# Two-layer sequence trunk: SSD with forgetting attention, then gated convolution

A Trainium2 kernel in Tile, and a series of changes to it. Each change is traced through the code, then its result is given.

Weights stream from DRAM through `wr` tiles as jobs; `wsplit` makes a high float32r part of each and, unless `lo_ahead` has already stored it, the low one, and `mm3` sums three products in PSUM to recover fp32 accuracy. TensorE runs in code order under `manual_schedule`, while the other engines are ordered by the scheduler from tile dependencies and priorities. In the first layer, `Steps` interleaves the SSD and attention steps with projection jobs, releasing each step once its needs are done and a modelled delay has passed. Most SBUF work shares tag `t`, weight pairs and attention parts share tag `q`, and all matmul outputs share eight PSUM banks. The second layer projects and gates values, applies a 31-tap convolution and a layer norm, and projects back to the residual.

## The inputs

The reference program's inputs, by name, type and shape:

~~~text
x: float32 [1, 512, 1024]
e_norm_pre: float32 [1, 1024]
e_w_in: float32 [1, 1024, 7200]
e_conv_w: float32 [1, 4, 2048]
e_conv_b: float32 [1, 2048]
e_dt_bias: float32 [1, 16]
e_a_log: float32 [1, 16]
e_d_skip: float32 [1, 16]
e_fgate_b: float32 [1, 16]
e_ssd_norm: float32 [1, 1024]
e_w_out: float32 [1, 2048, 1024]
e_norm_post: float32 [1, 1024]
o_norm_pre: float32 [1, 1024]
o_w_in: float32 [1, 1024, 6144]
o_conv_w: float32 [1, 31, 2048]
o_conv_b: float32 [1, 2048]
o_ln_g: float32 [1, 2048]
o_ln_b: float32 [1, 2048]
o_w_out: float32 [1, 2048, 1024]
o_norm_post: float32 [1, 1024]
~~~

## The kernel

This version passes the check below. Parts that the changes do not touch are left out, as marked.

~~~python
from contextlib import ExitStack
import concourse.bass as bass
import concourse.tile as tile
from concourse import mybir
from concourse.masks import make_identity
from concourse._compat import with_exitstack
F32 = mybir.dt.float32
F32R = mybir.dt.float32r
BF16 = mybir.dt.bfloat16
AF = mybir.ActivationFunctionType
ALU = mybir.AluOpType
AX = mybir.AxisListType
P = 128
S = 512
D = 1024
NB = S // P
KT = D // P
EPS = 1e-6
NEG = -1e30
C_Z = 0
C_ZF = 1024
C_XS = 2048
C_B = 3072
C_C = 3584
C_DT = 4096
C_Q = 4112
C_K = 5136
C_V = 6160
C_F = 7184
@with_exitstack
def trunk(
    ctx: ExitStack,
    tc: tile.TileContext,
    x, e_norm_pre, e_w_in, e_conv_w, e_conv_b, e_dt_bias, e_a_log, e_d_skip, e_fgate_b,
    e_ssd_norm, e_w_out, e_norm_post, o_norm_pre, o_w_in, o_conv_w, o_conv_b, o_ln_g, o_ln_b,
    o_w_out, o_norm_post, out,
):
    nc = tc.nc
    V, G, A, T = nc.vector, nc.gpsimd, nc.scalar, nc.tensor
    x, out = x[0], out[0]
    e_w_in, e_w_out, o_w_in, o_w_out = e_w_in[0], e_w_out[0], o_w_in[0], o_w_out[0]
    cp = ctx.enter_context(tc.tile_pool(name="const", bufs=1))
    rp = ctx.enter_context(tc.tile_pool(name="raw", bufs=3))
    ep = ctx.enter_context(tc.tile_pool(name="early", bufs=3))
    eh = ctx.enter_context(tc.tile_pool(name="earlyh", bufs=1))
    qp = ctx.enter_context(tc.tile_pool(name="q", bufs=7))
    tp = ctx.enter_context(tc.tile_pool(name="t", bufs=54))
    hp = ctx.enter_context(tc.tile_pool(name="spill", bufs=8, space=bass.MemoryType.DRAM))
    lop = ctx.enter_context(tc.tile_pool(name="los", bufs=64, space=bass.MemoryType.DRAM))
    sp = ctx.enter_context(tc.tile_pool(name="small", bufs=8))
    pp = ctx.enter_context(tc.tile_pool(name="psum", bufs=8, space=bass.MemoryType.PSUM))
    ctx.enter_context(tc.manual_schedule(engines={mybir.EngineType.PE}))
    HP = 601
    LA = 6
    LB = 5
    LC = 3
    NZ = [1,2]
    GLO = [3, 11]
    uid = [0]
    def nm(s):
        uid[0] += 1
        return f"{s}_{uid[0]}"
    def t2(s, dt=F32):
        return tp.tile([P, S], dt, tag="t", name=nm(s))
    def q8(s, shape, dt=F32R):
        return qp.tile([P] + shape, dt, tag="q", name=nm(s))
    def bank(s):
        return pp.tile([P, S], F32, tag="b", name=nm(s))
    def col(s, n=1, dt=F32, parts=P):
        return sp.tile([parts, n], dt, tag=f"c{n}", name=nm(s))
    def f32(t):
        return t.bitcast(F32)
    last_table = [None]
    def act(*a, **kw):
        if last_table[0] is None:
            i = A.activation(*a, **kw)
        else:
            with tc.issue_after(last_table[0]):
                i = A.activation(*a, **kw)
        last_table[0] = i.ins
        return i
    now = [0.0]
    def mm(o, l, r, start, stop):
        T.matmul(o, l, r, start=start, stop=stop, skip_group_check=True)
        now[0] += max(o.shape[-1] / 2400 + 0.014, 0.11)
    def tr(o, i, e):
        T.transpose(o, i, e)
        now[0] += 0.09
    def mm3(o, lh, ll, rh, rl, start, stop):
        mm(o, lh, rh, start, False)
        mm(o, lh, rl, False, False)
        mm(o, ll, rh, False, stop)
    def tok(b):
        return slice(b * P, (b + 1) * P)
    def split(hi, lo, src, hi_eng, lo_eng):
        hi_eng(hi, src)
        lo_eng.tensor_tensor(lo, src, f32(hi), ALU.subtract)
    def hilo(src, n=S, eng=None, s="hl", cast=None):
        h, l = t2(s + "h", F32R)[:, :n], t2(s + "l", F32R)[:, :n]
        split(h, l, src, cast or A.copy, eng or V)
        return h, l
    def load2(src, eng):
        ts = [t2("x") for _ in range(2)]
        for i in range(2):
            eng.dma_start(ts[i], src[:, i * S : (i + 1) * S])
        return ts
    def spill(t, s):
        d = hp.tile([P, S], F32, tag="h", name=nm(s))
        nc.sync.dma_start(d, t)
        return d
    def unspill(d, s):
        t = t2(s)
        nc.sync.dma_start(t, d)
        return t
    last_load, last_cast = [None], [None]
    evacs = []
    def evacuated(i):
        evacs.append((state["run"], i.ins))
    def cast(hi, src):
        done = [i for n, i in evacs if n <= state["split"] - 3]
        if done:
            with tc.issue_after(done[-1]):
                last_cast[0] = A.copy(hi, src).ins
        else:
            last_cast[0] = A.copy(hi, src).ins
    def wload(w, r0, nk, c0, n):
        raw = rp.tile([P, 1024], F32, tag="wr", name=nm("wr"))
        last_load[0] = nc.sync.dma_start(raw[:, : nk * n].rearrange("p (k f) -> p k f", k=nk),
                                         w[r0 : r0 + nk * P, c0 : c0 + n].rearrange("(k p) f -> p k f", p=P)).ins
        return raw
    def wtiles(small):
        if small:
            return [[t2("ws", F32R) for _ in range(2)] for _ in range(2)]
        q = q8("w", [2, 1024])
        return [[q[:, 0, :]], [q[:, 1, :]]]
    def lo_load(hl, lo):
        n = 1024 // len(hl[1])
        for i, t in enumerate(hl[1]):
            nc.sync.dma_start(f32(t), lo[:, i * n : (i + 1) * n])
    def wsplit(j):
        _, _, nk, _, n = j.spec
        hl = j.hl if j.lo is not None else wtiles(j.small)
        w = 1024 // len(hl[0])
        for i in range(len(hl[0])):
            src = j.raw[:, i * w : (i + 1) * w]
            if j.lo is not None:
                cast(hl[0][i], src)
            else:
                cast(hl[0][i], src)
                for c in range(0, w, S if j.eng is G else w):
                    sl = slice(c, c + (S if j.eng is G else w))
                    j.eng.tensor_tensor(hl[1][i][:, sl], src[:, sl], f32(hl[0][i])[:, sl], ALU.subtract)
        m = w // n
        return [lambda k, t=t: t[k // m][:, k % m * n : (k % m + 1) * n] for t in hl]
    def lo_ahead(js):
        def load(j):
            w, r0, nk, c0, n = j.spec
            t = ep.tile([P, 1024], F32, tag="e", name=nm("pre"))
            with tc.issue_after(last_load[0]):
                nc.sync.dma_start(t.rearrange("p (k f) -> p k f", k=nk),
                                  w[r0 : r0 + nk * P, c0 : c0 + n].rearrange("(k p) f -> p k f", p=P))
            return t
        def sub(t):
            h = eh.tile([P, 1024], F32R, tag="eh", name=nm("prh"))
            for i in range(2):
                sl = slice(i * S, i * S + S)
                with tc.issue_after(last_cast[0]):
                    A.copy(h[:, sl], t[:, sl])
                V.tensor_tensor(t.bitcast(F32R)[:, sl], t[:, sl], f32(h)[:, sl], ALU.subtract)
        def store(j, t):
            j.lo = lop.tile([P, 1024], F32, tag="lo", name=nm("lo"))
            nc.sync.dma_start(j.lo, t)
        loaded = []
        for i in range(len(js) + 2):
            if i > 1:
                sub(loaded[i - 2])
            if i > 2:
                store(js[i - 3], loaded[i - 3])
            if i < len(js):
                loaded.append(load(js[i]))
            yield
        store(js[-1], loaded[-1])
    jobs = []
    state = dict(loaded=0, split=0, run=0)
    ahead = {}
    class Job:
        def __init__(self, w, r0, nk, c0, n, run, eng=None):
            self.spec, self.run, self.make = (w, r0, nk, c0, n), run, None if w is not None else eng
            self.lo = None
            jobs.append(self)
            self.eng = eng or (V if len(jobs) % 2 else G)
            self.small = False
            if w is not None and eng is V and len(jobs) % 16 in GLO:
                self.eng = G
    def load_to(n):
        while state["loaded"] < min(n, len(jobs)):
            j = jobs[state["loaded"]]
            state["loaded"] += 1
            if j.make:
                continue
            j.raw = wload(*j.spec)
            if j.lo is not None:
                j.hl = wtiles(j.small)
                lo_load(j.hl, j.lo)
    def split_to(n):
        while state["split"] < min(n, len(jobs)):
            load_to(state["split"] + 1)
            j = jobs[state["split"]]
            with tc.high_priority(offset=100):
                j.w = j.make() if j.make else wsplit(j)
            state["split"] += 1
        load_to(n + 2)
    def chunks():
        i = state["run"]
        split_to(i + 1)
        first = True
        for _ in jobs[i].run(*jobs[i].w):
            if first:
                split_to(i + 1 + ahead.get(i, 2))
                first = False
            yield
        state["run"] = i + 1
    early = iter(())
    done = {}
    class Steps:
        def __init__(self):
            self.todo = []
            self.credit = 0.0
            self.until = 0
        def add(self, name, fn, *needs, pe=True):
            self.todo.append((name, fn, needs, pe))
        def at(self, s):
            if any(n not in done for n, _ in s[2]):
                return None
            return max([0.0] + [done[n] + d for n, d in s[2]])
        def go(self, s):
            self.todo.remove(s)
            s[1]()
            done[s[0]] = now[0]
        def step(self):
            while True:
                s = next((s for s in self.todo if self.at(s) is not None and self.at(s) <= now[0]), None)
                if s is None:
                    return False
                self.go(s)
                if s[3]:
                    return True
        def others(self):
            while True:
                s = next((s for s in self.todo if not s[3] and self.at(s) is not None and self.at(s) <= now[0]), None)
                if s is None:
                    return
                self.go(s)
        def chunk(self):
            self.others()
            left = 8 * (self.until - state["run"])
            self.credit += sum(s[3] for s in self.todo) / max(left, 8)
            while self.credit >= 1.0:
                self.credit = self.credit - 1.0 if self.step() else 0.99
                if self.credit == 0.99:
                    break
        def rest(self):
            while self.todo:
                if not self.step():
                    s = min((s for s in self.todo if self.at(s) is not None), key=self.at)
                    now[0] = max(now[0], self.at(s))
    def run(n, after=None):
        for _ in range(n):
            for c, _ in enumerate(chunks()):
                if after is not None:
                    after()
                i = state["run"]
                if 5 <= i < 13 or 26 <= i:
                    if (8 * i + c) % (16 if i >= JO else 7 if i >= 26 else 8) == 0:
                        next(early, None)
    mark = {}
    def rstd_of(ss, n):
        v = col("var", ss.shape[-1])
        V.tensor_scalar(v, ss, 1.0 / n, EPS, ALU.mult, ALU.add)
        r = col("rstd", ss.shape[-1])
        mark["rstd"] = G.tensor_tensor(r, v, mhalf.to_broadcast([P, ss.shape[-1]]), ALU.pow).ins
        return r
    def sumsq(src, dst=None):
        ss = col("ss") if dst is None else dst
        n = src.shape[-1]
        junk = t2("junk") if n <= S else q8("junk", [D], F32)
        mark["sq"] = A.activation(junk[:, :n], src, AF.Square, accum_out=ss).ins
        return ss
    def scaled(dst, xs):
        s2 = col("s2", 2)
        for i, t in enumerate(xs):
            sumsq(t, s2[:, i : i + 1])
        if len(xs) == 2:
            V.tensor_tensor(s2[:, 0:1], s2[:, 0:1], s2[:, 1:2], ALU.add)
        r = rstd_of(s2[:, 0:1], D)
        for t, u in zip(xs, dst):
            mark["scale"] = V.tensor_scalar(u, t, r, None, ALU.mult).ins
    def to_uT(uh, ul, half, us, g0, rows_first=False):
        def transposes(kp, b):
            for j in range(2):
                k = 2 * kp + j
                tr(pbs[kp][:, j * 256 + b * P : j * 256 + (b + 1) * P],
                   us[b][k // 4][:, k % 4 * P : (k % 4 + 1) * P], ident)
        pbs = {}
        if rows_first:
            for kp in range(KT // 2):
                pbs[kp] = bank("uT")
                transposes(kp, 0)
        for kp in range(KT // 2):
            if not rows_first:
                pbs[kp] = bank("uT")
                transposes(kp, 0)
            transposes(kp, 1)
            pb = pbs[kp]
            for j in range(2):
                k = 2 * kp + j
                sl = slice(half * 256, half * 256 + 256)
                src = pb[:, j * 256 : (j + 1) * 256]
                g = g0[:, k : k + 1]
                i = A.activation(uh[k][:, sl], src, AF.Copy, scale=g)
                if state["run"]:
                    evacuated(i)
            for j in range(2):
                k = 2 * kp + j
                src = pb[:, j * 256 : (j + 1) * 256]
                g = g0[:, k : k + 1]
                V.scalar_tensor_tensor(ul[k][:, sl], src, g, f32(uh[k])[:, sl], ALU.mult, ALU.subtract)
    xq = [q8("x", [2, D], F32) for _ in range(2)]
    xb = [xq[b // 2][:, b % 2, :] for b in range(NB)]
    v1 = cp.tile([88, P], F32, name="v1")
    v2 = cp.tile([64, P], F32, name="v2")
# ... lines 332 to 336 left out
    ident = cp.tile([P, P], F32, name="ident")
    make_identity(nc, ident)
    mhalf = cp.tile([P, 1], F32, name="mhalf")
    G.memset(mhalf, -0.5)
    A.activation(col("warm"), mhalf, AF.Square)
    ones = cp.tile([P, P], F32, name="ones")
    G.memset(ones, 1.0)
    mrow = t2("mrow")[:, :P]
    G.memset(mrow, 0.0)
    G.affine_select(out=mrow, in_=mrow, compare_op=ALU.is_ge, fill=NEG, base=0,
                    pattern=[[-1, P]], channel_multiplier=1)
    maskT = cp.tile([P, P], F32, name="maskT")
    G.memset(maskT, 0.0)
    G.affine_select(out=maskT, in_=maskT, compare_op=ALU.is_ge, fill=NEG, base=0,
                    pattern=[[1, P]], channel_multiplier=-1)
    identb = cp.tile([P, P], BF16, name="identb")
    V.tensor_copy(identb, ident)
    maskq = cp.tile([P, P], BF16, name="maskq")
    V.tensor_copy(maskq, mrow)
    raw = t2("wdt")
    G.memset(raw[:, : KT * 48], 0.0)
    keep, stk = t2("keep")[:48, :], t2("stk")
    G.memset(keep, 1.0)
    G.memset(keep[0:16, :].rearrange("p (c l) -> p c l", l=P)[:, :, 0:1], 0.0)
    G.memset(stk, 0.0)
    r3 = raw[:, : KT * 48].rearrange("p (k f) -> p k f", k=KT)
    c0 = cp.tile([P, 8], F32, name="c0")
    pb = bank("pv")
    tr(pb[:, :8], v1[0:8, :], ident[:8, :8])
    V.tensor_copy(c0, pb[:, :8])
    ROWS = [(e_conv_b[0], 16), (e_ssd_norm[0], 8), (o_norm_pre[0], 8),
            (o_conv_b[0], 16), (o_ln_g[0], 16), (o_ln_b[0], 16)]
    o_cb, o_gssd, o_gpre1, o_cb1, o_lng, o_lnb = 8, 24, 32, 40, 56, 72
    dsk = cp.tile([P, 16], F32, name="dsk")
    bcol = cp.tile([48, 1], F32, name="bcol")
    scol = cp.tile([48, 1], F32, name="scol")
    kcol = cp.tile([48, 1], F32, name="kcol")
    alog = cp.tile([16, 1], F32, name="alog")
    c1 = cp.tile([P, 88], F32, name="c1")
    c2 = cp.tile([P, 64], F32, name="c2")
    cw = cp.tile([P, 496], F32, name="cw")
    def load_columns():
        G.memset(bcol, 0.0)
        G.memset(scol, -1.0)
        G.memset(scol[0:32, :], 1.0)
        G.memset(kcol, -1.0)
        nc.sync.dma_start(bcol[0:16, :], e_dt_bias[0].rearrange("(h o) -> h o", o=1))
        nc.sync.dma_start(bcol[32:48, :], e_fgate_b[0].rearrange("(h o) -> h o", o=1))
        nc.sync.dma_start(alog, e_a_log[0].rearrange("(h o) -> h o", o=1))
        nc.sync.dma_start(v2, e_conv_w[0].rearrange("k (t p) -> (k t) p", p=P))
        at = 8
# ... lines 388 to 391 left out
    def columns():
        pb = bank("pv")
        tr(pb[:, :88], v1, ident[:88, :88])
        tr(pb[:, 128:192], v2, ident[:64, :64])
        V.tensor_copy(c1, pb[:, :88])
        V.tensor_copy(c2, pb[:, 128:192])
    cvc = {}
    def conv_columns_load():
        v3 = cvc["v"] = t2("v3")
        nc.sync.dma_start(v3[:124, :].rearrange("p (a c) -> p a c", a=4),
                          o_conv_w[0].rearrange("k (t c) -> (k t) c", c=P).rearrange("(a p) c -> p a c", p=124))
# ... lines 403 to 416 left out
    ul = [t2("ul", F32R) for _ in range(KT)]
    def fm_chunks(pb, m, wh, wl, uh, ul, sl=slice(0, S)):
        for k in range(KT):
            mm3(pb[:m, sl], wh(k), wl(k), uh[k][:, sl], ul[k][:, sl], k == 0, k == KT - 1)
            yield
    def fm_job(w, c0, evac, uh, ul, eng=None):
        def go(wh, wl):
            pb = bank("m")
            yield from fm_chunks(pb, P, wh, wl, uh, ul)
            evac(pb)
        return Job(w, 0, KT, c0, P, go, eng)
    bcx, zs, yT, oT, vv, qk = {}, {}, {}, {}, {}, {}
    def conv4(pb, ti):
        acc = t2("cv")
        w = [c2[:, k * 16 + ti : k * 16 + ti + 1] for k in range(4)]
        with tc.high_priority(offset=HP):
            A.activation(acc, pb, AF.Identity, bias=c1[:, o_cb + ti : o_cb + ti + 1], scale=w[3])
            for s in range(1, 4):
                V.scalar_tensor_tensor(acc[:, s:], pb[:, : S - s], w[3 - s], acc[:, s:], ALU.mult, ALU.add)
        return acc
    BASE = {"B": (C_B, 8), "C": (C_C, 12), "x": (C_XS, 0)}
    def xbc(kind, i):
        base, t0 = BASE[kind]
        def evac(pb):
            bcx[kind, i] = conv4(pb, t0 + i)
            done[kind, i] = now[0]
        return fm_job(e_w_in, base + i * P, evac, uh, ul)
# ... lines 444 to 489 left out
    def z_fox(j):
        def evac(pb):
            oT[j] = t2("zf")
            A.copy(oT[j], pb)
            done["zf", j] = now[0]
        fm_job(e_w_in, C_ZF + j * P, evac, uh, ul)
    def qk_proj(j):
        def evac_q(pq):
            for s in range(2):
                h = 2 * j + s
                src = slice(64 * s, 64 * s + 64)
                QS, QX = t2("QS", F32R), t2("QX", F32R)
# ... lines 502 to 508 left out
        def evac_k(pk):
            for s in range(2):
                h = 2 * j + s
                src = slice(64 * s, 64 * s + 64)
                KS, KX = t2("KS", F32R), t2("KX", F32R)
# ... lines 514 to 522 left out
    RES = 10
# ... lines 524 to 527 left out
        def need(i, k):
            fn = stages[i][0]
            while at[i] < min(k + 1, nk):
                r = fn(at[i])
                if i == len(stages) - 1:
                    hl[at[i]] = r
                at[i] += 1
        def lead_in():
            most = max(lead for _, lead in stages)
            for k in range(most):
                for i, (_, lead) in enumerate(stages):
                    need(i, k + lead - most)
        def step(pb, b, k, wh, wl):
            h, l = hl[k]
            mm(pb, h[:, tok(b)], wh, k == 0, False)
            mm(pb, h[:, tok(b)], wl, False, False)
            mm(pb, l[:, tok(b)], wh, False, k == nk - 1)
# ... lines 545 to 627 left out
    def resid0(b):
        return load2(x[tok(b), :], nc.sync)
    def done0(b, y1):
        x1.append([spill(t, "x1") for t in y1])
        u = [t2("u") for _ in range(2)]
        scaled(u, y1)
        us1.append(u)
    def start1():
        for k in range(KT):
            uh1[k], ul1[k] = t2("uh1", F32R), t2("ul1", F32R)
        to_uT(uh1, ul1, 0, us1[0:2], c1[:, o_gpre1 : o_gpre1 + 8])
    JO = len(jobs)
# ... lines 640 to 642 left out
    NT = 16
    acc, hs, part, pv, sz = {}, {}, {}, {}, {}
    sums = []
    NPS = [0] * 8
    NPT = [10]*7+[8]
    NPE = [0]*7+[6]
    PACE_DVE = 1.03
    PACE_POOL = 0.45
    LEAD = 8
    MAN1 = False
    NSMALL = 4
    ENG1 = V
    def val_job(j):
        def evac(pb):
            pv[j] = pb
        fm_job(o_w_in, j * P, evac, uh1, ul1, ENG1)
    def gate_job(j):
        def evac(pb):
            glu(j, pv.pop(j), pb)
        fm_job(o_w_in, 2048 + j * P, evac, uh1, ul1, ENG1)
# ... lines 663 to 666 left out
        def product():
            hs[j] = t2("h1")
            V.tensor_tensor(hs[j], pv, sg, ALU.mult)
            hs["t", j] = clock[0]
# ... lines 671 to 678 left out
    HALVES = ((0, 256), (256, S))
    def glu_half(j, half, pv, pg):
        sl = slice(*HALVES[half])
        if half == 0:
# ... lines 683 to 700 left out
    def w31(k, j):
        return cw[:, k * 16 + j : k * 16 + j + 1]
    clock = [0]
    later = []
    def defer(n, fn):
        later.append((clock[0] + n, fn))
    def tap_job(j):
        n = NPE[j // 2]
        def diagonals():
            ts = []
            for i in range(n):
                if i % 4 == 0:
                    ts.append(t2("dg"))
                A.activation(ts[-1][:, tok(i % 4)], ident, AF.Copy, scale=w31(29 - i, j))
            return [ts]
        def go(ts):
            a = pacc[j] = bank("acc")
            for i in range(n):
                s = i + 1
                mm(a[:, s:], ts[i // 4][:, tok(i % 4)], hs[j][:, : S - s], i == 0, i == n - 1)
                yield
            pacc["t", j] = clock[0]
# ... lines 723 to 727 left out
        def prod(i):
            if i < n * len(js):
                j, s = js[i % len(js)], s0 + i // len(js)
                prs[i] = t2("prod")
                A.activation(prs[i][:, s:], hs[j][:, : S - s], AF.Copy, scale=w31(30 - s, j))
# ... lines 733 to 765 left out
                def prod(i):
                    if i < n:
                        s = 1 + i
                        c = max(lo, s)
                        prs[i] = t2("prod")
                        A.activation(prs[i][:, c:hi], h[:, c - s : hi - s], AF.Copy, scale=w31(30 - s, j))
# ... lines 772 to 785 left out
    def pool_stream():
        yield from pool_halves((0, 1))
        for j in range(2, NT):
            while j not in hs or clock[0] < hs["t", j] + (3 if j > 1 else 0):
                yield
            yield from pool_adds((j,), 1 + NPE[j // 2], NPT[j // 2] - 1, False)
    def take(j):
        while not part.get(j) or clock[0] < part[j][0][1] + 4:
            yield False
        return part[j].pop(0)[0]
# ... lines 796 to 859 left out
    def tap():
        for _ in range(2):
            turn[0] ^= 1
            if next(lanes[turn[0]], False):
                return True
        return False
# ... lines 866 to 910 left out
    def stats2():
        for i, n in enumerate(("mu", "rs")):
            st[n] = bank(n)
            for b in range(NB):
                mm(st[n][:, tok(b)], ones, st["d", i][:, tok(b)], True, True)
    act1 = {}
    def lnorm(j):
        t = acc.pop(j)
        V.tensor_tensor(t, t, st["mu"], ALU.subtract)
        V.tensor_tensor(t, t, st["rs"], ALU.mult)
        act1[j] = t2("s")
        act(act1[j], t, AF.Silu, bias=c1[:, o_lnb + j : o_lnb + j + 1], scale=c1[:, o_lng + j : o_lng + j + 1])
    def lgate(j):
        G.tensor_tensor(act1[j], act1[j], sz[j], ALU.mult)
    def done1(b, y1):
        for f in range(2):
            nc.sync.dma_start(out[tok(b), f * S : (f + 1) * S], y1[f])
    out_proj(o_w_out, [(lnorm, LA), (lgate, LB), (lambda j: hilo(act1.pop(j)), LC)],
             NT, gpost1, lambda b: [unspill(d, "x1") for d in x1[b]], done1, {})
    split_order = []
    first = [bank("dtf"), bank("m"), bank("m"), bank("m")]
    dh, dl = t2("dh", F32R)[:, : KT * 48], t2("dl", F32R)[:, : KT * 48]
    wdt = [lambda k, t=t: t[:, k * 48 : (k + 1) * 48] for t in (dh, dl)]
    us = [[xb[b][:, :S], xb[b][:, S:]] for b in range(NB)]
    load_to(1)
    nc.sync.dma_start(r3[:, :, 0:16], e_w_in[:, C_DT : C_DT + 16].rearrange("(k p) f -> p k f", p=P))
    nc.sync.dma_start(r3[:, :, 32:48], e_w_in[:, C_F : C_F + 16].rearrange("(k p) f -> p k f", p=P))
    for b in range(2):
        scaled(us[b], us[b])
    for b in range(2, 4):
        nc.sync.dma_start(xb[b], x[tok(b), :])
        if b == 2:
            load_to(2)
    load_columns()
    jobs[0].eng, jobs[1].eng = V, V
    with tc.issue_after(mark["sq"]), tc.issue_after(mark["rstd"]), tc.issue_after(mark["scale"]):
        split_to(1)
    to_uT(uh, ul, 0, us[0:2], c0, True)
    split(dh, dl, raw[:, : KT * 48], A.copy, V)
    for b in range(2, 4):
        scaled(us[b], us[b])
        with tc.issue_after(mark["sq"]):
            split_to(b)
    ws = [wdt] + [jobs[i].w for i in range(3)]
    def together(js, half):
        gens = [fm_chunks(first[i], P if i else 48, *ws[i], uh, ul, slice(half * 256, half * 256 + 256)) for i in js]
        for _ in zip(*gens):
            pass
        for g in gens:
            for _ in g:
                pass
# ... lines 962 to 964 left out
    columns()
    to_uT(uh, ul, 1, us[2:4], c0)
    together((3,), 0)
    together((0, 1), 1)
    together((2,), 1)
    together((3,), 1)
    state["run"] = 3
    pdt = first[0]
    split_to(4)
    def row(s, dt=F32):
        return t2(s, dt)[:48, :]
    with tc.high_priority(offset=HP):
        v = row("v")
        V.tensor_scalar(v, pdt[:48, :], bcol, scol, ALU.add, ALU.mult)
        ab = row("ab")
        A.activation(ab, v, AF.Abs)
        e = row("e")
        act(e, ab, AF.Exp, scale=-1.0)
        acol = cp.tile([16, 1], F32, name="acol")
        act(acol, alog, AF.Exp)
        V.tensor_scalar(kcol[0:16, :], acol, -1.0, None, ALU.mult)
        u1 = row("u1")
        V.tensor_scalar(u1, e, 1.0, None, ALU.add)
        ln = row("ln")
        act(ln, u1, AF.Ln)
        ru = row("ru")
        act(ru, ln, AF.Exp, scale=-1.0)
        d1 = row("d1")
        V.tensor_scalar(d1, u1, 1.0, None, ALU.subtract)
        V.tensor_tensor(d1, e, d1, ALU.subtract)
        V.tensor_tensor(d1, d1, ru, ALU.mult)
        V.tensor_tensor(ln, ln, d1, ALU.add)
        spl = row("spl")
        V.scalar_tensor_tensor(spl, v, 0.0, ln, ALU.max, ALU.add)
        lnd = row("lnd")
        V.tensor_scalar(lnd[0:16, :], spl[0:16, :], 1e-37, None, ALU.max)
        act(lnd[0:16, :], lnd[0:16, :], AF.Ln)
        da = row("da")
        V.tensor_scalar(da, spl, kcol, None, ALU.mult)
        cs = row("cs")
        V.tensor_tensor_scan(cs, keep, da, 0.0, ALU.mult, ALU.add)
        V.tensor_tensor(stk[32:48, :], lnd[0:16, :], cs[0:16, :], ALU.subtract)
        ee = row("ee")
        for c in range(NB):
            act(ee[0:16, tok(c)], cs[0:16, tok(c)], AF.Exp, bias=cs[0:16, (c + 1) * P - 1 : (c + 1) * P], scale=-1.0)
        V.tensor_tensor(stk[0:16, :], spl[0:16, :], ee[0:16, :], ALU.mult)
        act(stk[96:112, :], cs[0:16, :], AF.Exp)
    chl = cp.tile([80, 2, S], F32R, name="chl")
    csh, csl = chl[:, 0, :], chl[:, 1, :]
    A.copy(csh[0:48, :], cs)
    V.tensor_tensor(csl[0:48, :], cs, f32(csh)[0:48, :], ALU.subtract)
    V.tensor_scalar(chl[64:80], f32(chl)[32:48], -1.0, None, ALU.mult)
    cs2 = cp.tile([48, S], F32R, name="cs2")
    sel2 = cp.tile([48, 16], F32R, name="sel2")
    G.memset(f32(cs2), 0.0)
    V.tensor_copy(cs2[0:16, :], f32(csh)[0:16, :])
    V.tensor_copy(cs2[32:48, :], f32(csl)[0:16, :])
    V.tensor_tensor(sel2, ident[0:48, 0:16], ident[0:48, 32:48], ALU.add)
    tk = cp.tile([P, NB, P], F32, name="tk")
    cdec = cp.tile([P, 16, NB], F32, name="cdec")
    dg = sp.tile([16, 16, NB], F32, tag="dg", name="dg", bufs=1)
    cse = cs[0:16, :].rearrange("p (c l) -> p c l", l=P)[:, :, P - 1]
    V.tensor_tensor(dg, ident[0:16, 0:16].unsqueeze(2).to_broadcast([16, 16, NB]),
                    cse.unsqueeze(1).to_broadcast([16, 16, NB]), ALU.mult)
    for i, (kind, k) in enumerate((("B", 0), ("C", 0), ("x", 0))):
        bcx[kind, k] = conv4(first[1 + i], BASE[kind][1] + k)
        done[kind, k] = now[0]
    done["dt"] = now[0]
    def decay_chain():
        pb = bank("tk")
        for c in range(NB):
            tr(pb[:, tok(c)], stk[:, tok(c)], ident)
        V.tensor_copy(tk, pb.rearrange("p (c f) -> p c f", c=NB))
        pb = bank("cd")
        mm(pb[:, :64], ones[0:16, :], dg.rearrange("p h c -> p (h c)"), True, True)
        act(cdec.rearrange("p h c -> p (h c)"), pb[:, :64], AF.Exp)
    def v4(t):
        return t.rearrange("p (c h d) -> p c h d", c=2, h=4)
    def h4(t):
        return t.rearrange("p (h d) -> p h d", h=4)
    def q256(t, c):
        return t[c // 2][:, c % 2 * 256 : c % 2 * 256 + 256]
    SG = {}
    DL = [2, 7, 4, 11, 4, 9, 4, 9, 9, 3, 3, 6]
    def silus(g):
        st = SG[g] = {}
        Bf, Cf = bcx.pop(("B", g)), bcx.pop(("C", g))
        st["x"] = [bcx.pop(("x", 2 * g + i)) for i in range(2)]
        for t in (Bf, Cf, *st["x"]):
            act(t, t, AF.Silu)
        if g < 2:
            act(zs[g], zs[g], AF.Silu)
        st["Bf"], st["Cf"] = Bf, Cf
    def bc_parts(g):
        st = SG[g]
        eng = G if g else V
        st["B"] = hilo(st["Bf"], eng=eng)
        st["C"] = hilo(st.pop("Cf"), eng=eng)
    def x_tokens(g, i):
        def hb(q, c0):
            ap = tk[:, c0 : c0 + 2, q * 32 + 4 * g : q * 32 + 4 * g + 4]
            return ap.unsqueeze(3).to_broadcast([P, 2, 4, 64])
# ... lines 1067 to 1083 left out
    def xe_parts(g, i):
        xe = SG[g]["xe"]
        xe[i] = hilo(xe[i], eng=G)
    def b_tokens(g):
        Bf = SG[g].pop("Bf")
        pb = bank("Bt")
        for c in range(3):
            tr(pb[:, tok(c)], Bf[:, tok(c)], ident)
        with tc.high_priority(offset=HP):
            SG[g]["Bt"] = hilo(pb[:, :384], 384)
    def cbT(g):
        st = SG[g]
        cb = bank("cb")
        for c in range(NB):
            mm3(cb[:, tok(c)], st["B"][0][:, tok(c)], st["B"][1][:, tok(c)], st["C"][0][:, tok(c)], st["C"][1][:, tok(c)], True, True)
        st["cb"] = t2("cbs")
        with tc.high_priority(offset=HP):
            A.copy(st["cb"], cb)
    def states(g):
        S_ = SG[g]
# ... lines 1104 to 1108 left out
        H = S_["H"] = [t2("H") for _ in range(2)]
# ... lines 1110 to 1117 left out
    def state_parts(g):
        H = SG[g]["H"]
        r = []
        for i, w in enumerate((512, 256)):
            r.append(hilo(H[i][:, :w], w))
        SG[g]["H"] = [p[0] for p in r], [p[1] for p in r]
    def yoff(g):
# ... lines 1125 to 1127 left out
        HH, HL = st.pop("H")
# ... lines 1129 to 1139 left out
    def seg(h):
        bc = bank("bc")
        mm(bc, sel2[:, h : h + 1].to_broadcast([48, P]), cs2, True, True)
        s = t2("seg")
        for c in range(NB):
          with tc.high_priority(offset=HP):
            V.scalar_tensor_tensor(s[:, tok(c)], bc[:, tok(c)], tk[:, c, 32 + h : 33 + h], maskT, ALU.add, ALU.add)
        act(s, s, AF.Exp)
        ms[h] = s
    def mprod(h):
        s = ms[h]
        V.tensor_tensor(s, s, SG[h // 4]["cb"], ALU.mult)
        ms[h] = hilo(s)
    def ydiag(h):
        st = SG[h // 4]
        hh = h % 4
        if hh == 0:
            st["yd"] = [bank("yd") for _ in range(2)]
        mh, ml = ms.pop(h)
        for c in range(NB):
            o = q256(st["yd"], c)[:, hh * 64 : hh * 64 + 64]
            xh, xl = [q256([p[i] for p in st["xd"]], c)[:, hh * 64 : hh * 64 + 64] for i in range(2)]
            mm3(o, mh[:, tok(c)], ml[:, tok(c)], xh, xl, True, True)
    def gate(g):
        with tc.high_priority(offset=HP):
            st = SG[g]
            y, yd = st["y"], st["yd"]
            for i in range(2):
                V.tensor_tensor(y[i], y[i], yd[i], ALU.add)
                ys = y[i].rearrange("p (c f) -> p c f", c=2)
                V.tensor_tensor(ys, ys, zs[g // 2][:, 2 * i : 2 * i + 2, g % 2 * 256 : g % 2 * 256 + 256], ALU.mult)
    def gate_sums(g):
        with tc.high_priority(offset=HP):
            y = SG[g]["y"]
            ss = col("ss", 4)
            for c in range(NB):
                sumsq(q256(y, c), ss[:, c : c + 1])
            SG[g]["r"] = rstd_of(ss, 256)
    def gate_scale(g):
        with tc.high_priority(offset=HP):
            y, r = SG[g]["y"], SG[g]["r"]
            for c in range(NB):
                V.tensor_scalar(q256(y, c), q256(y, c), r[:, c : c + 1], None, ALU.mult)
    def to_yT(g, f):
        y = SG[g]["y"]
        pb = bank("yT")
        for c in range(NB):
            tr(pb[:, tok(c)], q256(y, c)[:, f * P : (f + 1) * P], ident)
        k = 2 * g + f
        yT[k] = t2("yT")
        with tc.high_priority(offset=HP):
          A.activation(yT[k], pb, AF.Copy, scale=c1[:, o_gssd + k : o_gssd + k + 1])
        if f == 1:
            del SG[g]
    def fox_silus(a):
        for j in range(4 * a, 4 * a + 4):
            act(oT[j], oT[j], AF.Silu)
    def ssd(steps):
        add = steps.add
        add("tk", decay_chain, ("dt", 24))
        for g in range(4):
# ... lines 1201 to 1205 left out
            for i in range(2):
                add(("xt", g, i), lambda g=g, i=i: x_tokens(g, i), *([(("xt", g, 0), 0)] if i else [(("silu", g), DL[1]), ("tk", 3)]))
                add(("xep", g, i), lambda g=g, i=i: xe_parts(g, i), (("xt", g, i), DL[2]), pe=False)
            add(("Bt", g), lambda g=g: b_tokens(g), (("silu", g), DL[1]))
            add(("cb", g), lambda g=g: cbT(g), (("bcp", g), DL[3]))
            for h in range(4 * g, 4 * g + 4):
                need = [(("cb", g), 1)]
                if h > 3:
                    need.append((("yd", h - 4), 0))
                add(("seg", h), lambda h=h: seg(h), *need)
                add(("mp", h), lambda h=h: mprod(h), (("seg", h), DL[4]), pe=False)
# ... lines 1217 to 1220 left out
                if h % 4:
                    need.append((("yd", h - 1), 0))
                elif g:
                    need.append((("gate", g - 1), 3))
                add(("yd", h), lambda h=h: ydiag(h), *need)
                if h % 4 == 1:
                    add(("yo", g), lambda g=g: yoff(g), (("hp", g), DL[8]))
            add(("gate", g), lambda g=g: gate(g), (("yd", 4 * g + 3), 0), (("yo", g), 0), (("silu", g // 2), 0), pe=False)
            add(("gq", g), lambda g=g: gate_sums(g), (("gate", g), DL[9]), pe=False)
            add(("gs", g), lambda g=g: gate_scale(g), (("gq", g), DL[10]), pe=False)
            for f in range(2):
                add(("yT", g, f), lambda g=g, f=f: to_yT(g, f), *([(("yT", g, 0), 0)] if f else [(("gs", g), DL[11])]))
    def attention(steps):
        pr, ph, pl = {}, {}, {}
        osum = [None]
        def sa(h, i):
            QS, QX = qk["q", h]
            KS, KX = qk["k", h]
            L = P * (i + 1)
            qs = tok(i)
            ps = bank("s")
            mm(ps[:, :L], QS[:, qs], KS[:, :L], True, False)
            mm(ps[:, :L], QX[0:68, qs], KX[0:68, :L], False, False)
            mm(ps[:, L - P : L], identb, maskq, False, True)
            with tc.high_priority(offset=HP):
                nmx = col("nmx")
                V.tensor_reduce(nmx, ps[:, :L], AX.X, ALU.max, negate=True)
                p = pr[h, i] = t2("pr")
                rs = col("rs")
                act(p[:, :L], ps[:, :L], AF.Exp, bias=nmx, accum_out=rs)
                ri = col("ri")
                V.reciprocal(ri, rs)
                G.tensor_scalar(p[:, :L], p[:, :L], ri, 1.0, ALU.mult, ALU.mult)
            if i == NB - 1:
                del qk["q", h], qk["k", h]
        def sb(h, i):
            if i == 0:
                ph[h], pl[h] = q8("ph", [NB, S]), q8("pl", [NB, S])
            p = pr.pop((h, i))
            pb = bank("pT")
            for kb in range(i + 1):
                tr(pb[:, tok(kb)], p[:, tok(kb)], ident)
            src = pb.rearrange("p (k q) -> p k q", k=NB)[:, : i + 1, :]
            with tc.high_priority(offset=HP):
                split(ph[h][:, : i + 1, tok(i)], pl[h][:, : i + 1, tok(i)], src, A.copy, V)
        def sc(h):
            po = bank("o")
            hh, hl = ph.pop(h), pl.pop(h)
            for kb in range(NB):
                v = vv[h // 4, kb // 2][kb % 2][:, h % 4 * P : h % 4 * P + P]
                d = slice(kb * P, S)
                mm(po[:, d], v, hh[:, kb, d], kb == 0, False)
                mm(po[0:64, d], v[:, :64], hl[:, kb, d], False, kb == NB - 1)
            if h % 2 == 0:
                osum[0] = t2("os")
            rows = slice(64 * (h % 2), 64 * (h % 2) + 64)
            A.copy(osum[0][rows, :], po[64:128, :])
            V.tensor_tensor(osum[0][rows, :], osum[0][rows, :], po[0:64, :], ALU.add)
            if h % 2:
                V.tensor_tensor(oT[h // 2], oT[h // 2], osum[0], ALU.mult)
# ... lines 1281 to 1298 left out
    for j in jobs[6:40]:
        j.eng = G
    early = lo_ahead([j for j in jobs[J1:] if not j.make][:48])
    run(1)
    steps = Steps()
    steps.until = JO + 3
    conv_columns_load()
    ssd(steps)
    attention(steps)
    run(16, steps.chunk)
    conv_columns()
    run(JO - 1 - state["run"], steps.chunk)
    leads[0]()
    run(4, steps.chunk)
    steps.rest()
    gpost.extend(load2(e_norm_post[0].partition_broadcast(P), nc.sync))
    for i in range(NSMALL):
        jobs[J1 + i].small = True
        jobs[J1 + i].eng = V if i % 2 else G
    for i in range(8):
        ahead[J1 - 8 + i] = max(2, min(NSMALL, 3 + 2 * (i - 2)) + 7 - i)
    for i in range(4):
        jobs[JO1 + i].small = True
    for i in range(8):
        jobs[JO1 + i].eng = V
    ahead[JO1 - 3], ahead[JO1 - 2], ahead[JO1 - 1], ahead[JO1] = 3, 4, 4, 4
    run(J1 - state["run"])
    for _ in early:
        pass
    if MAN1:
        ctx.enter_context(tc.manual_schedule(engines={mybir.EngineType.DVE, mybir.EngineType.Activation, mybir.EngineType.Pool}))
    first = [bank("m") for _ in range(4)]
    split_to(J1 + 4)
    for half in range(2):
        sl = slice(half * 256, half * 256 + 256)
        if half == 1:
            to_uT(uh1, ul1, 1, us1[2:4], c1[:, o_gpre1 : o_gpre1 + 8])
        for i in range(4):
            wh, wl = jobs[J1 + i].w
            for k, _ in enumerate(fm_chunks(first[i], P, wh, wl, uh1, ul1, sl)):
                if half and k % 2:
                    tick()
            if i % 2:
                glu_half(i // 2, half, first[i - 1], first[i])
    state["run"] = J1 + 4
    run(JO1 - J1 - 4 - NZ[0] - NZ[1], tick)
    while len(sums) < NT:
        tick()
        assert clock[0] < 5000
    gpost1.extend(load2(o_norm_post[0].partition_broadcast(P), nc.sync))
    stats1()
    run(NZ[0])
    stats2()
    leads[1]()
    run(NZ[1])
    run(len(jobs) - state["run"])
_INS = ["x", "e_norm_pre", "e_w_in", "e_conv_w", "e_conv_b", "e_dt_bias", "e_a_log", "e_d_skip", "e_fgate_b",
        "e_ssd_norm", "e_w_out", "e_norm_post", "o_norm_pre", "o_w_in", "o_conv_w", "o_conv_b", "o_ln_g",
        "o_ln_b", "o_w_out", "o_norm_post"]
_OUTS = [((1, 512, 1024), "float32")]
def kernel(**inputs):
# ... lines 1360 to 1366 left out
    for name in _INS:
        a = _np.ascontiguousarray(inputs[name])
        arrays[f"in_{name}_dram"] = a
        args.append(nc.dram_tensor(f"in_{name}_dram", a.shape, _mybir.dt.from_np(a.dtype), kind="ExternalInput").ap())
    for i, (shape, dtype) in enumerate(_OUTS):
        dt = _mybir.dt.from_np(_np.dtype(dtype))
        args.append(nc.dram_tensor(f"out_{i}_dram", shape, dt, kind="ExternalOutput").ap())
# ... lines 1374 to 1379 left out
~~~

## The check

Each version is built for the chip and then run in the instruction-level simulator with its race detector on. The run must end, and the outputs must be finite and agree with the reference within bounds. A version can fail by a data race (a PSUM bank conflict among them), a semaphore race, a deadlock, NaN or inf, wrong values, a read of memory that it has not written, or a refusal by the build. The simulator fills memory that was never written with NaN and refuses most reads of bytes that still belong to an earlier tile. Tile gives a tile its slot at its first write; tiles of one tag take their slots in the order in which the code first writes them, while other ready work may be reordered; a deadlock over slots is found when the kernel is built.

## Change 1, to the kernel above

~~~diff
--- before.py
+++ after.py
@@ -1161,25 +1161,22 @@
             xh, xl = [q256([p[i] for p in st["xd"]], c)[:, hh * 64 : hh * 64 + 64] for i in range(2)]
             mm3(o, mh[:, tok(c)], ml[:, tok(c)], xh, xl, True, True)
     def gate(g):
-        with tc.high_priority(offset=HP):
-            st = SG[g]
-            y, yd = st["y"], st["yd"]
-            for i in range(2):
-                V.tensor_tensor(y[i], y[i], yd[i], ALU.add)
-                ys = y[i].rearrange("p (c f) -> p c f", c=2)
-                V.tensor_tensor(ys, ys, zs[g // 2][:, 2 * i : 2 * i + 2, g % 2 * 256 : g % 2 * 256 + 256], ALU.mult)
+        st = SG[g]
+        y, yd = st["y"], st["yd"]
+        for i in range(2):
+            V.tensor_tensor(y[i], y[i], yd[i], ALU.add)
+            ys = y[i].rearrange("p (c f) -> p c f", c=2)
+            V.tensor_tensor(ys, ys, zs[g // 2][:, 2 * i : 2 * i + 2, g % 2 * 256 : g % 2 * 256 + 256], ALU.mult)
     def gate_sums(g):
-        with tc.high_priority(offset=HP):
-            y = SG[g]["y"]
-            ss = col("ss", 4)
-            for c in range(NB):
-                sumsq(q256(y, c), ss[:, c : c + 1])
-            SG[g]["r"] = rstd_of(ss, 256)
+        y = SG[g]["y"]
+        ss = col("ss", 4)
+        for c in range(NB):
+            sumsq(q256(y, c), ss[:, c : c + 1])
+        SG[g]["r"] = rstd_of(ss, 256)
     def gate_scale(g):
-        with tc.high_priority(offset=HP):
-            y, r = SG[g]["y"], SG[g]["r"]
-            for c in range(NB):
-                V.tensor_scalar(q256(y, c), q256(y, c), r[:, c : c + 1], None, ALU.mult)
+        y, r = SG[g]["y"], SG[g]["r"]
+        for c in range(NB):
+            V.tensor_scalar(q256(y, c), q256(y, c), r[:, c : c + 1], None, ALU.mult)
     def to_yT(g, f):
         y = SG[g]["y"]
         pb = bank("yT")
@@ -1242,15 +1239,14 @@
             mm(ps[:, :L], QS[:, qs], KS[:, :L], True, False)
             mm(ps[:, :L], QX[0:68, qs], KX[0:68, :L], False, False)
             mm(ps[:, L - P : L], identb, maskq, False, True)
-            with tc.high_priority(offset=HP):
-                nmx = col("nmx")
-                V.tensor_reduce(nmx, ps[:, :L], AX.X, ALU.max, negate=True)
-                p = pr[h, i] = t2("pr")
-                rs = col("rs")
-                act(p[:, :L], ps[:, :L], AF.Exp, bias=nmx, accum_out=rs)
-                ri = col("ri")
-                V.reciprocal(ri, rs)
-                G.tensor_scalar(p[:, :L], p[:, :L], ri, 1.0, ALU.mult, ALU.mult)
+            nmx = col("nmx")
+            V.tensor_reduce(nmx, ps[:, :L], AX.X, ALU.max, negate=True)
+            p = pr[h, i] = t2("pr")
+            rs = col("rs")
+            act(p[:, :L], ps[:, :L], AF.Exp, bias=nmx, accum_out=rs)
+            ri = col("ri")
+            V.reciprocal(ri, rs)
+            G.tensor_scalar(p[:, :L], p[:, :L], ri, 1.0, ALU.mult, ALU.mult)
             if i == NB - 1:
                 del qk["q", h], qk["k", h]
         def sb(h, i):
~~~

The change removes the `tc.high_priority(offset=HP)` wrappers from `gate`, `gate_sums`, `gate_scale` and the softmax part of `sa`, leaving their instructions as they were. Two things are to be checked: whether the banks `ps` and `yd` are released without waiting on TensorE work ordered behind their next users, and whether the eight `c1` slots serve `nmx`, `rs`, `ri`, `var` and `rstd` without a circular wait.

`ps` has two readers, `V.tensor_reduce(nmx, ps[:, :L], AX.X, ALU.max, negate=True)` and the `AF.Exp` after it. They need the three matmuls printed above them and no TensorE work below. `yd` holds two banks read by the adds in `gate`, a step that runs only once `("yd", 4 * g + 3)` and `("yo", g)` are done. Every matmul behind those operands therefore stands earlier in TensorE's kept order. Without a wrapper a reader may be picked later, but it waits on nothing behind its bank's next user.

One `sa` call takes three `c1` tiles and reads each for the last time in that call: `nmx` in the exponential, `rs` in `V.reciprocal`, `ri` in the GpSimd multiply. `scaled` likewise finishes with its width-1 `var` and `rstd` before it returns. `gate_sums` passes a width-4 `ss`, so its tiles have tag `c4`: four `rstd`, one `ss` and one `var` fill six of eight slots at most. First writes in a tag, `p` in `t` included, keep code order whatever the priority, and the diff moves no first write and no last read, so no slot wait comes to point forwards.

Verdict: it passes the check.

Result: the version passed the check.

## Change 2, on top of change 1

~~~diff
--- before.py
+++ after.py
@@ -40,21 +40,21 @@
     x, out = x[0], out[0]
     e_w_in, e_w_out, o_w_in, o_w_out = e_w_in[0], e_w_out[0], o_w_in[0], o_w_out[0]
     cp = ctx.enter_context(tc.tile_pool(name="const", bufs=1))
-    rp = ctx.enter_context(tc.tile_pool(name="raw", bufs=3))
+    rp = ctx.enter_context(tc.tile_pool(name="raw", bufs=2))
     ep = ctx.enter_context(tc.tile_pool(name="early", bufs=3))
     eh = ctx.enter_context(tc.tile_pool(name="earlyh", bufs=1))
     qp = ctx.enter_context(tc.tile_pool(name="q", bufs=7))
-    tp = ctx.enter_context(tc.tile_pool(name="t", bufs=54))
+    tp = ctx.enter_context(tc.tile_pool(name="t", bufs=56))
     hp = ctx.enter_context(tc.tile_pool(name="spill", bufs=8, space=bass.MemoryType.DRAM))
     lop = ctx.enter_context(tc.tile_pool(name="los", bufs=64, space=bass.MemoryType.DRAM))
     sp = ctx.enter_context(tc.tile_pool(name="small", bufs=8))
     pp = ctx.enter_context(tc.tile_pool(name="psum", bufs=8, space=bass.MemoryType.PSUM))
     ctx.enter_context(tc.manual_schedule(engines={mybir.EngineType.PE}))
     HP = 601
-    LA = 6
-    LB = 5
-    LC = 3
-    NZ = [1,2]
+    LA = 5
+    LB = 4
+    LC = 2
+    NZ = [2, 1]
     GLO = [3, 11]
     uid = [0]
     def nm(s):
@@ -209,7 +209,7 @@
             with tc.high_priority(offset=100):
                 j.w = j.make() if j.make else wsplit(j)
             state["split"] += 1
-        load_to(n + 2)
+        load_to(n + 1)
     def chunks():
         i = state["run"]
         split_to(i + 1)
@@ -945,12 +945,12 @@
     jobs[0].eng, jobs[1].eng = V, V
     with tc.issue_after(mark["sq"]), tc.issue_after(mark["rstd"]), tc.issue_after(mark["scale"]):
         split_to(1)
-    to_uT(uh, ul, 0, us[0:2], c0, True)
+    to_uT(uh, ul, 0, us[0:2], c0)
     split(dh, dl, raw[:, : KT * 48], A.copy, V)
     for b in range(2, 4):
         scaled(us[b], us[b])
-        with tc.issue_after(mark["sq"]):
-            split_to(b)
+    with tc.issue_after(mark["sq"]):
+        split_to(3)
     ws = [wdt] + [jobs[i].w for i in range(3)]
     def together(js, half):
         gens = [fm_chunks(first[i], P if i else 48, *ws[i], uh, ul, slice(half * 256, half * 256 + 256)) for i in js]
@@ -973,42 +973,38 @@
     split_to(4)
     def row(s, dt=F32):
         return t2(s, dt)[:48, :]
-    with tc.high_priority(offset=HP):
-        v = row("v")
-        V.tensor_scalar(v, pdt[:48, :], bcol, scol, ALU.add, ALU.mult)
-        ab = row("ab")
-        A.activation(ab, v, AF.Abs)
-        e = row("e")
-        act(e, ab, AF.Exp, scale=-1.0)
-        acol = cp.tile([16, 1], F32, name="acol")
-        act(acol, alog, AF.Exp)
-        V.tensor_scalar(kcol[0:16, :], acol, -1.0, None, ALU.mult)
-        u1 = row("u1")
-        V.tensor_scalar(u1, e, 1.0, None, ALU.add)
-        ln = row("ln")
-        act(ln, u1, AF.Ln)
-        ru = row("ru")
-        act(ru, ln, AF.Exp, scale=-1.0)
-        d1 = row("d1")
-        V.tensor_scalar(d1, u1, 1.0, None, ALU.subtract)
-        V.tensor_tensor(d1, e, d1, ALU.subtract)
-        V.tensor_tensor(d1, d1, ru, ALU.mult)
-        V.tensor_tensor(ln, ln, d1, ALU.add)
-        spl = row("spl")
-        V.scalar_tensor_tensor(spl, v, 0.0, ln, ALU.max, ALU.add)
-        lnd = row("lnd")
-        V.tensor_scalar(lnd[0:16, :], spl[0:16, :], 1e-37, None, ALU.max)
-        act(lnd[0:16, :], lnd[0:16, :], AF.Ln)
-        da = row("da")
-        V.tensor_scalar(da, spl, kcol, None, ALU.mult)
-        cs = row("cs")
-        V.tensor_tensor_scan(cs, keep, da, 0.0, ALU.mult, ALU.add)
-        V.tensor_tensor(stk[32:48, :], lnd[0:16, :], cs[0:16, :], ALU.subtract)
-        ee = row("ee")
-        for c in range(NB):
-            act(ee[0:16, tok(c)], cs[0:16, tok(c)], AF.Exp, bias=cs[0:16, (c + 1) * P - 1 : (c + 1) * P], scale=-1.0)
-        V.tensor_tensor(stk[0:16, :], spl[0:16, :], ee[0:16, :], ALU.mult)
-        act(stk[96:112, :], cs[0:16, :], AF.Exp)
+    v = row("v")
+    V.tensor_scalar(v, pdt[:48, :], bcol, scol, ALU.add, ALU.mult)
+    ab = row("ab")
+    A.activation(ab, v, AF.Abs)
+    e = row("e")
+    act(e, ab, AF.Exp, scale=-1.0)
+    acol = cp.tile([16, 1], F32, name="acol")
+    act(acol, alog, AF.Exp)
+    V.tensor_scalar(kcol[0:16, :], acol, -1.0, None, ALU.mult)
+    u1 = row("u1")
+    V.tensor_scalar(u1, e, 1.0, None, ALU.add)
+    ln = row("ln")
+    act(ln, u1, AF.Ln)
+    ru = row("ru")
+    V.reciprocal(ru, u1)
+    d1 = row("d1")
+    V.tensor_scalar(d1, u1, 1.0, None, ALU.subtract)
+    V.tensor_tensor(d1, e, d1, ALU.subtract)
+    V.tensor_tensor(d1, d1, ru, ALU.mult)
+    V.tensor_tensor(ln, ln, d1, ALU.add)
+    spl = row("spl")
+    V.scalar_tensor_tensor(spl, v, 0.0, ln, ALU.max, ALU.add)
+    lnd = row("lnd")
+    V.tensor_scalar(lnd[0:16, :], spl[0:16, :], 1e-37, None, ALU.max)
+    act(lnd[0:16, :], lnd[0:16, :], AF.Ln)
+    da = row("da")
+    V.tensor_scalar(da, spl, kcol, None, ALU.mult)
+    keep = row("keep")
+    G.memset(keep, 1.0)
+    G.memset(keep[0:16, :].rearrange("p (c l) -> p c l", l=P)[:, :, 0:1], 0.0)
+    cs = row("cs")
+    V.tensor_tensor_scan(cs, keep, da, 0.0, ALU.mult, ALU.add)
     chl = cp.tile([80, 2, S], F32R, name="chl")
     csh, csl = chl[:, 0, :], chl[:, 1, :]
     A.copy(csh[0:48, :], cs)
@@ -1020,6 +1016,14 @@
     V.tensor_copy(cs2[0:16, :], f32(csh)[0:16, :])
     V.tensor_copy(cs2[32:48, :], f32(csl)[0:16, :])
     V.tensor_tensor(sel2, ident[0:48, 0:16], ident[0:48, 32:48], ALU.add)
+    stk = t2("stk")
+    G.memset(stk, 0.0)
+    V.tensor_tensor(stk[32:48, :], lnd[0:16, :], cs[0:16, :], ALU.subtract)
+    ee = row("ee")
+    for c in range(NB):
+        act(ee[0:16, tok(c)], cs[0:16, tok(c)], AF.Exp, bias=cs[0:16, (c + 1) * P - 1 : (c + 1) * P], scale=-1.0)
+    V.tensor_tensor(stk[0:16, :], spl[0:16, :], ee[0:16, :], ALU.mult)
+    act(stk[96:112, :], cs[0:16, :], AF.Exp)
     tk = cp.tile([P, NB, P], F32, name="tk")
     cdec = cp.tile([P, 16, NB], F32, name="cdec")
     dg = sp.tile([16, 16, NB], F32, tag="dg", name="dg", bufs=1)
@@ -1257,8 +1261,7 @@
             for kb in range(i + 1):
                 tr(pb[:, tok(kb)], p[:, tok(kb)], ident)
             src = pb.rearrange("p (k q) -> p k q", k=NB)[:, : i + 1, :]
-            with tc.high_priority(offset=HP):
-                split(ph[h][:, : i + 1, tok(i)], pl[h][:, : i + 1, tok(i)], src, A.copy, V)
+            split(ph[h][:, : i + 1, tok(i)], pl[h][:, : i + 1, tok(i)], src, A.copy, V)
         def sc(h):
             po = bank("o")
             hh, hl = ph.pop(h), pl.pop(h)
@@ -1315,7 +1318,7 @@
         ahead[J1 - 8 + i] = max(2, min(NSMALL, 3 + 2 * (i - 2)) + 7 - i)
     for i in range(4):
         jobs[JO1 + i].small = True
-    for i in range(8):
+    for i in range(2, 8):
         jobs[JO1 + i].eng = V
     ahead[JO1 - 3], ahead[JO1 - 2], ahead[JO1 - 1], ahead[JO1] = 3, 4, 4, 4
     run(J1 - state["run"])
~~~

The change resizes `raw` and `t`, shortens load look-ahead and output-projection leads, drops several priorities, computes `ru` by reciprocal, and builds `keep` and `stk` later. Two things are to be checked: whether each `wr` load with two slots waits only on casts that can issue before it, and whether the later `stk` is zeroed and its three row groups written before `decay_chain` transposes it.

`split_to` loads a job before splitting it and ends with `load_to(n + 1)`. When job n's `raw` is loaded, `wsplit` has been traced for jobs 0 to n-1, so two `wr` slots leave it waiting at most on a job loaded before it. That job's readers, the copy in `cast` and the subtraction on `j.eng`, are earlier in code, and the edge in `cast` goes to an evacuation already in `evacs`. The opening `load_to(1)` and `load_to(2)` take the two empty slots. In space, 3 × 4 KiB + 54 × 2 KiB and 2 × 4 KiB + 56 × 2 KiB are both 120 KiB per partition.

`G.memset(stk, 0.0)` covers all of the new tile. VectorE then writes rows 32:48 and 0:16 and ScalarE rows 96:112, from `lnd`, `cs`, `spl` and `ee`, all computed above. `decay_chain` looks `stk` up when its step calls it, after this block, so its transposes depend on these writes. The new `keep` gets ones and its chunk-start zeros before the scan, and `V.reciprocal(ru, u1)` equals exp(-ln `u1`).

Verdict: it passes the check.

Result: the version passed the check.

## Change 3, to the kernel above

~~~diff
--- before.py
+++ after.py
@@ -949,8 +949,8 @@
     split(dh, dl, raw[:, : KT * 48], A.copy, V)
     for b in range(2, 4):
         scaled(us[b], us[b])
-        with tc.issue_after(mark["sq"]):
-            split_to(b)
+    with tc.issue_after(mark["sq"]):
+        split_to(3)
     ws = [wdt] + [jobs[i].w for i in range(3)]
     def together(js, half):
         gens = [fm_chunks(first[i], P if i else 48, *ws[i], uh, ul, slice(half * 256, half * 256 + 256)) for i in js]
@@ -973,42 +973,38 @@
     split_to(4)
     def row(s, dt=F32):
         return t2(s, dt)[:48, :]
-    with tc.high_priority(offset=HP):
-        v = row("v")
-        V.tensor_scalar(v, pdt[:48, :], bcol, scol, ALU.add, ALU.mult)
-        ab = row("ab")
-        A.activation(ab, v, AF.Abs)
-        e = row("e")
-        act(e, ab, AF.Exp, scale=-1.0)
-        acol = cp.tile([16, 1], F32, name="acol")
-        act(acol, alog, AF.Exp)
-        V.tensor_scalar(kcol[0:16, :], acol, -1.0, None, ALU.mult)
-        u1 = row("u1")
-        V.tensor_scalar(u1, e, 1.0, None, ALU.add)
-        ln = row("ln")
-        act(ln, u1, AF.Ln)
-        ru = row("ru")
-        act(ru, ln, AF.Exp, scale=-1.0)
-        d1 = row("d1")
-        V.tensor_scalar(d1, u1, 1.0, None, ALU.subtract)
-        V.tensor_tensor(d1, e, d1, ALU.subtract)
-        V.tensor_tensor(d1, d1, ru, ALU.mult)
-        V.tensor_tensor(ln, ln, d1, ALU.add)
-        spl = row("spl")
-        V.scalar_tensor_tensor(spl, v, 0.0, ln, ALU.max, ALU.add)
-        lnd = row("lnd")
-        V.tensor_scalar(lnd[0:16, :], spl[0:16, :], 1e-37, None, ALU.max)
-        act(lnd[0:16, :], lnd[0:16, :], AF.Ln)
-        da = row("da")
-        V.tensor_scalar(da, spl, kcol, None, ALU.mult)
-        cs = row("cs")
-        V.tensor_tensor_scan(cs, keep, da, 0.0, ALU.mult, ALU.add)
-        V.tensor_tensor(stk[32:48, :], lnd[0:16, :], cs[0:16, :], ALU.subtract)
-        ee = row("ee")
-        for c in range(NB):
-            act(ee[0:16, tok(c)], cs[0:16, tok(c)], AF.Exp, bias=cs[0:16, (c + 1) * P - 1 : (c + 1) * P], scale=-1.0)
-        V.tensor_tensor(stk[0:16, :], spl[0:16, :], ee[0:16, :], ALU.mult)
-        act(stk[96:112, :], cs[0:16, :], AF.Exp)
+    v = row("v")
+    V.tensor_scalar(v, pdt[:48, :], bcol, scol, ALU.add, ALU.mult)
+    ab = row("ab")
+    A.activation(ab, v, AF.Abs)
+    e = row("e")
+    act(e, ab, AF.Exp, scale=-1.0)
+    acol = cp.tile([16, 1], F32, name="acol")
+    act(acol, alog, AF.Exp)
+    V.tensor_scalar(kcol[0:16, :], acol, -1.0, None, ALU.mult)
+    u1 = row("u1")
+    V.tensor_scalar(u1, e, 1.0, None, ALU.add)
+    ln = row("ln")
+    act(ln, u1, AF.Ln)
+    ru = row("ru")
+    V.reciprocal(ru, u1)
+    d1 = row("d1")
+    V.tensor_scalar(d1, u1, 1.0, None, ALU.subtract)
+    V.tensor_tensor(d1, e, d1, ALU.subtract)
+    V.tensor_tensor(d1, d1, ru, ALU.mult)
+    V.tensor_tensor(ln, ln, d1, ALU.add)
+    spl = row("spl")
+    V.scalar_tensor_tensor(spl, v, 0.0, ln, ALU.max, ALU.add)
+    lnd = row("lnd")
+    V.tensor_scalar(lnd[0:16, :], spl[0:16, :], 1e-37, None, ALU.max)
+    act(lnd[0:16, :], lnd[0:16, :], AF.Ln)
+    da = row("da")
+    V.tensor_scalar(da, spl, kcol, None, ALU.mult)
+    keep = row("keep")
+    G.memset(keep, 1.0)
+    G.memset(keep[0:16, :].rearrange("p (c l) -> p c l", l=P)[:, :, 0:1], 0.0)
+    cs = row("cs")
+    V.tensor_tensor_scan(cs, keep, da, 0.0, ALU.mult, ALU.add)
     chl = cp.tile([80, 2, S], F32R, name="chl")
     csh, csl = chl[:, 0, :], chl[:, 1, :]
     A.copy(csh[0:48, :], cs)
~~~

The change moves the early `split_to` calls after both `scaled` calls, drops the priority around the dt rows, computes `ru` by reciprocal, and rewrites that block with a new `keep`, ending at `cs`. Two things are to be checked: whether the `keep` that `V.tensor_tensor_scan` reads has zeros at chunk starts, and whether `stk` holds its computed rows when `decay_chain` transposes it.

The new `keep` is filled with 1.0 and then, on rows 0:16, set to 0.0 at columns 0, 128, 256 and 384. Both memsets precede `V.tensor_tensor_scan(cs, keep, da, 0.0, ALU.mult, ALU.add)` on the same tile, so the running sum restarts at every chunk and `cs` is right.

`stk` is allocated once, beside the first `keep`, and cleared by `G.memset(stk, 0.0)`. The three writes that filled rows 32:48, 0:16 and 96:112 stood after the scan; the diff removes them with `ee`, and the rewritten block ends at `cs`. `decay_chain` therefore transposes four blocks of zeros, and all of `tk` is 0.

`seg` adds `tk[:, c, 32 + h : 33 + h]`, which should carry ln dt - cs of the source token. With 0 there, a kept weight is exp(cs_l) in place of dt_s·exp(cs_l - cs_s). Since `da` is a softplus times a negative `kcol`, cs is at most 0 and these exponentials lie between 0 and 1. The memory was written and stays finite, so the SSD branch delivers wrong numbers.

Verdict: it gives wrong values.

Result: the version gave wrong values.

~~~text
output 0 (1, 512, 1024): relative error 1.079e+00 (under 2e-2 is asked for); farthest at (0, 75, 541): -36.78817367553711 for 51.740135192871094
~~~

## Change 4, to the kernel above

~~~diff
--- before.py
+++ after.py
@@ -270,13 +270,16 @@
                 if after is not None:
                     after()
                 i = state["run"]
-                if 5 <= i < 13 or 26 <= i:
-                    if (8 * i + c) % (16 if i >= JO else 7 if i >= 26 else 8) == 0:
+                if 5 <= i < 13 or 26 <= i < J1 - 2:
+                    if (8 * i + c) % (7 if i >= 26 else 8) == 0:
                         next(early, None)
     mark = {}
-    def rstd_of(ss, n):
+    def rstd_of(ss, n, pre=None):
         v = col("var", ss.shape[-1])
-        V.tensor_scalar(v, ss, 1.0 / n, EPS, ALU.mult, ALU.add)
+        if pre is None:
+            V.tensor_scalar(v, ss, 1.0 / n, EPS, ALU.mult, ALU.add)
+        else:
+            V.scalar_tensor_tensor(v, ss, 1.0 / n, pre, ALU.mult, ALU.add)
         r = col("rstd", ss.shape[-1])
         mark["rstd"] = G.tensor_tensor(r, v, mhalf.to_broadcast([P, ss.shape[-1]]), ALU.pow).ins
         return r
@@ -286,13 +289,13 @@
         junk = t2("junk") if n <= S else q8("junk", [D], F32)
         mark["sq"] = A.activation(junk[:, :n], src, AF.Square, accum_out=ss).ins
         return ss
+    def part_var(ss, n):
+        p = col("pre")
+        V.tensor_scalar(p, ss, 1.0 / n, EPS, ALU.mult, ALU.add)
+        return p
     def scaled(dst, xs):
-        s2 = col("s2", 2)
-        for i, t in enumerate(xs):
-            sumsq(t, s2[:, i : i + 1])
-        if len(xs) == 2:
-            V.tensor_tensor(s2[:, 0:1], s2[:, 0:1], s2[:, 1:2], ALU.add)
-        r = rstd_of(s2[:, 0:1], D)
+        pre = part_var(sumsq(xs[0]), D)
+        r = rstd_of(sumsq(xs[1]), D, pre)
         for t, u in zip(xs, dst):
             mark["scale"] = V.tensor_scalar(u, t, r, None, ALU.mult).ins
     def to_uT(uh, ul, half, us, g0, rows_first=False):
@@ -346,8 +349,8 @@
     G.affine_select(out=mrow, in_=mrow, compare_op=ALU.is_ge, fill=NEG, base=0,
                     pattern=[[-1, P]], channel_multiplier=1)
     maskT = cp.tile([P, P], F32, name="maskT")
-    G.memset(maskT, 0.0)
-    G.affine_select(out=maskT, in_=maskT, compare_op=ALU.is_ge, fill=NEG, base=0,
+    G.memset(maskT, 1.0)
+    G.affine_select(out=maskT, in_=maskT, compare_op=ALU.is_ge, fill=0.0, base=0,
                     pattern=[[1, P]], channel_multiplier=-1)
     identb = cp.tile([P, P], BF16, name="identb")
     V.tensor_copy(identb, ident)
~~~

The change alters when `early` advances, folds the first half's sum of squares into the variance through `part_var`, and fills `maskT` with ones and zeros. Two things are to be checked: whether each job's `j.lo` has the same status at `load_to` and at `wsplit`, and whether the values in `maskT` suit the way `seg` combines them before its `AF.Exp`.

`load_to` makes `j.hl` only when `j.lo` is set, and `wsplit` tests `j.lo` again. Before `early` is drained, loads reach job `J1 + 5`: `ahead` for job `J1 - 1` is 4, so `split_to(J1 + 4)` ends in `load_to(J1 + 6)`. The eight advances for jobs 5 to 12 store the first five low parts and the next advance the sixth, before those loads. The status agrees.

`maskT` now holds 1.0 where l is at or past the source token s and 0.0 where l is before it. `seg` still combines it by `ALU.add, ALU.add`, so the exponent is cs_l - cs_s + ln dt_s plus that value. With `NEG` gone, l < s is not suppressed. There cs_l - cs_s is a sum of up to 127 non-negative steps, because `da` is never above 0; steps averaging 0.75 already make it 95.

fp32 exp overflows near 88.7, so wherever the exponent passes that, `act(s, s, AF.Exp)` writes inf into the `seg` tile. The kept side is also e times too large, but the inf arises before any output is compared.

Verdict: it produces NaN or inf.

Result: the version produced NaN or inf.

~~~text
NonfiniteError: dt.float32@seg_166_993_set:[[512, 128], [1, 512]]_acted has 1508 nonfinite elements, 2.301025390625%
~~~
